# A change to a kernel

A Trainium2 kernel in Tile for eight cores. Each change is traced through the code before it is run; then its result is given, and at the end why.

## The inputs

From the reference program:

~~~python
D_MODEL = 1024
BATCH = 1
SEQ = 512
DEPTH = 2
CHUNK = 64
Q_BLOCK = 128
EPS = 1e-6
ML_HEADS = 4
ML_HD = 256
ML_W = ML_HEADS * ML_HD
ML_CONV = 4
GLA_HEADS = 4
GLA_DK = 64
GLA_DV = 128
GLA_WK = GLA_HEADS * GLA_DK
GLA_W = GLA_HEADS * GLA_DV
GLA_RANK = 16
GLA_TAU = 16.0
DSA_HEADS = 4
DSA_HD = 128
DSA_W = DSA_HEADS * DSA_HD
IDX_HEADS = 8
IDX_DIM = 64
TOPK_MAX = 256
REL_BUCKETS = 32
REL_MAX_DIST = 128
D_MIX = ML_W + GLA_W + DSA_W
COLUMN_LAYOUT = (
    ('ml_q', ML_W), ('ml_k', ML_W), ('ml_v', ML_W), ('ml_o', ML_W), ('ml_z', ML_W),
    ('ml_i', ML_HEADS), ('ml_f', ML_HEADS),
    ('gla_q', GLA_WK), ('gla_k', GLA_WK), ('gla_v', GLA_W), ('gla_a', GLA_RANK), ('gla_r', GLA_W),
    ('dsa_q', DSA_W), ('dsa_k', DSA_W), ('dsa_v', DSA_W), ('dsa_z', DSA_W),
    ('idx_q', IDX_HEADS * IDX_DIM), ('idx_k', IDX_DIM), ('idx_w', IDX_HEADS),
)
N_IN = sum(width for _, width in COLUMN_LAYOUT)
kernel_name = 'hybrid_mlstm_gla_dsa_block'
def setup_float32(seed: int = 0) -> dict:
    key = jax.random.key(0)
    ks = jax.random.split(key, 16)
    f32 = jnp.float32
    def nrm(k, shape, scale):
        return jax.random.normal(k, shape, f32) * scale
    x = nrm(ks[0], (BATCH, SEQ, D_MODEL), 1.0)
    norm_g = 1.0 + nrm(ks[1], (DEPTH, D_MODEL), 0.02)
    w_in = nrm(ks[2], (DEPTH, D_MODEL, N_IN), D_MODEL ** -0.5)
    ml_conv_w = nrm(ks[3], (DEPTH, ML_CONV, 2 * ML_W), ML_CONV ** -0.5)
    ml_conv_b = nrm(ks[4], (DEPTH, 2 * ML_W), 0.02)
    ml_b_i = nrm(ks[5], (DEPTH, ML_HEADS), 0.1)
    ml_b_f = jnp.linspace(3.0, 6.0, ML_HEADS, dtype=f32)[None, :] + nrm(ks[6], (DEPTH, ML_HEADS), 0.1)
    ml_norm_g = 1.0 + nrm(ks[7], (DEPTH, ML_W), 0.02)
    gla_w_a = nrm(ks[8], (DEPTH, GLA_RANK, GLA_WK), GLA_RANK ** -0.5)
    gla_b_a = nrm(ks[9], (DEPTH, GLA_WK), 0.02)
    gla_norm_g = 1.0 + nrm(ks[10], (DEPTH, GLA_W), 0.02)
    dsa_q_g = 1.0 + nrm(ks[11], (DEPTH, DSA_HD), 0.02)
    dsa_k_g = 1.0 + nrm(ks[12], (DEPTH, DSA_HD), 0.02)
    w_out = nrm(ks[13], (DEPTH, D_MIX, D_MODEL), D_MIX ** -0.5)
    rel_bias = nrm(ks[14], (REL_BUCKETS, DSA_HEADS), 0.2)
    return {'x': x, 'norm_g': norm_g, 'w_in': w_in, 'ml_conv_w': ml_conv_w, 'ml_conv_b': ml_conv_b,
            'ml_b_i': ml_b_i, 'ml_b_f': ml_b_f, 'ml_norm_g': ml_norm_g, 'gla_w_a': gla_w_a,
            'gla_b_a': gla_b_a, 'gla_norm_g': gla_norm_g, 'dsa_q_g': dsa_q_g, 'dsa_k_g': dsa_k_g,
            'w_out': w_out, 'rel_bias': rel_bias}
def setup_float32(seed=0):
    import zlib
    import numpy as np
    out = dict(_drawn_inputs(seed))
    spreads = {}
    factors = {'ml_conv_b': 7.647,
     'ml_b_i': 64.0,
     'ml_norm_g': 4.67,
     'gla_b_a': 8.0,
     'gla_norm_g': 7.009,
     'dsa_q_g': 8.0,
     'dsa_k_g': 8.0,
     'rel_bias': 19.316}
    for name, (base, spread) in spreads.items():
        noise = np.random.default_rng([zlib.crc32(name.encode()), seed]).standard_normal(out[name].shape)
        drawn = base * np.exp(spread * noise) if base else spread * noise
        out[name] = jnp.asarray(drawn.astype(out[name].dtype))
    for name, factor in factors.items():
        out[name] = (out[name] * factor).astype(out[name].dtype)
    return out
def setup_inputs():
    return {k: jnp.asarray(v).astype(jnp.bfloat16) for k, v in setup_float32(0).items()}
~~~

## The kernel

This version passes the check below. Parts that the changes do not touch are left out, as marked.

~~~python
import math
import numpy as np
import ml_dtypes
from concourse import mybir, bass
ACT = mybir.ActivationFunctionType
ALU = mybir.AluOpType
AX = mybir.AxisListType
bf = mybir.dt.bfloat16
f32 = mybir.dt.float32
EPS = 1e-6
G8 = [list(range(8))]
OFF = {}
_o = 0
for _n, _w in (
    ("ml_q", 1024), ("ml_k", 1024), ("ml_v", 1024), ("ml_o", 1024), ("ml_z", 1024), ("ml_i", 4), ("ml_f", 4),
    ("gla_q", 256), ("gla_k", 256), ("gla_v", 512), ("gla_a", 16), ("gla_r", 512),
    ("dsa_q", 512), ("dsa_k", 512), ("dsa_v", 512), ("dsa_z", 512), ("idx_q", 512), ("idx_k", 64), ("idx_w", 8),
):
    OFF[_n] = _o
    _o += _w
ML = dict(q=0, k=256, v=512, o=768, z=1024, i=1280, f=1281, dk=1282, dv=1410)
GD = dict(iq=0, ik=512, iw=576, gq=584, gk=648, gv=712, gr=840, ga=968, dq=984, dz=1496)
WCOLS = 2008
NR = 8
NEG = -1e30
BIGN = -1e18
def input_shard_spec():
    return {}
# ... lines 29 to 53 left out
def kernel(tc, ins, outs):
    nc = tc.nc
    V, S, P, T, SY = nc.vector, nc.scalar, nc.gpsimd, nc.tensor, nc.sync
# ... lines 57 to 65 left out
    c_trd = nc.inline_tensor(np.concatenate([tri - mid, mid, 1.0 - mid, np.ones((128, 1), np.float32)], 1).astype(np.float32), name="c_trd")
# ... lines 67 to 73 left out
    c_io = nc.inline_tensor(np.concatenate([np.tile(np.arange(8.0), (128, 1)), np.where(r < 64, -1 / 16, 1 / 16)[:, None], np.where(r < 64, np.log(0.125), 0.0)[:, None]], 1).astype(np.float32), name="c_io")
    with tc.sbuf_pool(name="sb", bufs=1) as sp, tc.psum_pool(name="ps", bufs=1) as pp, tc.tile_pool(name="dr", bufs=1, space=bass.MemoryType.DRAM) as dp:
        def mm(shape=(128, 512)):
            return pp.tile(list(shape), f32, name="mm", tag="mm", bufs=4)
        def tp(shape=(128, 512)):
            return pp.tile(list(shape), bf, name="tp", tag="tp", bufs=2)
        def ac(shape=(128, 512)):
            return pp.tile(list(shape), f32, name="ac", tag="ac", bufs=2)
        def tpf(shape=(128, 512)):
            return pp.tile(list(shape), f32, name="tpf", tag="tp", bufs=2)
        pools = [sp]
        def st(shape, dt=f32, name=None, **kw):
            return pools[-1].tile(list(shape), dt, name=name, **kw)
        keep = st
        def perm(shape, dt=f32, name=None, **kw):
            return sp.tile(list(shape), dt, name=name, **kw)
        def local(fn, nm, *a):
            with tc.sbuf_pool(name=nm, bufs=1, reuse_waits="tile") as q:
                pools.append(q)
                fn(*a)
                pools.pop()
        xs = st([128, 4, 1024], bf, "xs", tag="big")
        xv = ins["x"][0].rearrange("(n p) d -> p n d", p=128)
        idb = st([128, 128], bf, "idb")
        S.dma_start(out=idb[:], in_=c_idb[:, :])
# ... lines 99 to 111 left out
        S.dma_start(out=g0[:], in_=ins["norm_g"][0].rearrange("(k p) -> p k", p=128))
        S.dma_start(out=ohs[:], in_=c_oh[:, bass.ds(384 - hd * 128, 640)])
        S.dma_start(out=rbs[:], in_=ins["rel_bias"][:, :])
# ... lines 115 to 118 left out
        trd = st([128, 131], f32, "trd")
        aT = st([17, 512], bf, "aT")
# ... lines 121 to 129 left out
        mhalf = st([128, 4], f32, "mhalf")
        P.memset(mhalf[:], -0.5)
        W = [st([128, 8, WCOLS], bf, f"W{l}") for l in range(2)]
# ... lines 133 to 137 left out
        scr = dp.tile([128 * 2560], bf, name="scr")
        g0f = st([128, 8], f32, "g0f")
        def warm_pe(k, ps=None):
            if ps is None:
                ps = mm()
            for _ in range(k):
                T.matmul(ps[:], lhsT=wz[:, 0:128], rhs=wz[:], start=True, stop=True)
        def rsq(out, in_, n):
            P.tensor_scalar(out, in_, 1.0 / n, EPS, ALU.mult, ALU.add)
            P.tensor_tensor(out=out, in0=out, in1=mhalf[: out.shape[0], : out.shape[1]], op=ALU.pow)
        rs = st([128, 4], f32, "rs")
# ... lines 149 to 152 left out
        PE = mybir.EngineType.PE
        POOL = mybir.EngineType.Pool
        def rs_vec():
            V.tensor_scalar(hrs[:], rs[:], 0.5, None, ALU.mult)
            V.tensor_tensor(rs2[:], rs[:], rs[:], ALU.mult)
            V.tensor_scalar(rsh[:], rs2[:], 0.5, None, ALU.mult)
        def rs_small(l):
            if l == 1:
                V.tensor_reduce(ss[:], rxx_[1][:, :, :].rearrange("p r (a t) -> p t r a", a=2), AX.XY, ALU.add)
                rsq(rs[:], ss[:], 1024.0)
                rs_vec()
        def rs_bcast():
            r2 = st([128, 2, 4], bf, "rs_hl")
            rb = st([128, 2, 4, 128], bf, "rb_hl")
            V.tensor_copy(r2[:, 0, :], rs[:])
            V.tensor_tensor(r2[:, 1, :], rs[:], r2[:, 0, :], ALU.subtract)
            V.tensor_copy(rb[:], r2[:].unsqueeze(3).to_broadcast([128, 2, 4, 128]))
            return rb
        def rs_spread(ps, rb):
            for n in range(4):
                for a in range(2):
                    T.matmul(ps[:, n * 128:(n + 1) * 128], lhsT=rb[:, a, n, :], rhs=idb[:], start=a == 0, stop=a == 1)
# ... lines 175 to 182 left out
        PRE = tc.manual_schedule(engines={mybir.EngineType.DVE, mybir.EngineType.Activation})
# ... lines 184 to 186 left out
        def sq(n):
            S.activation(sqj[:], xs[:, n, :], ACT.Square, accum_out=ss[:, n:n + 1])
        pts = [pp.tile([128, 2, 512], bf, name="xt", tag=tg, bufs=nb) for tg, nb in (("mm", 4),) * 4 + (("tp", 2),) * 2 + (("ac", 2),)]
# ... lines 190 to 213 left out
        X = [xg0[:, k, :] for k in range(8)]
        Xall = xg0[:, :, :]
        def load(l, dst, src, n):
            wv = ins["w_in"][l].rearrange("(k p) c -> p k c", p=128)
            return W[l][:, :, dst:dst + n], wv[:, :, src]
        def ml_loads(l):
            def ld(nm):
                o, i = load(l, ML[nm], bass.ds(hd * 256 + OFF["ml_" + nm], 256), 256)
                SY.dma_start(out=o, in_=i)
# ... lines 223 to 248 left out
        def gd_loads(l, c, part):
            def small(o, i):
                SY.dma_start(out=o, in_=i)
            def head(nm, col, n):
                o, i = load(l, GD[nm], bass.ds(hd * n + OFF[col], n), n)
                SY.dma_start(out=o, in_=i)
            if part == 0:
                c.wa = perm([17, 128], bf, f"wa{l}")
                c.small = perm([128, 4], bf, f"gsm{l}")
                c.ikk = sp.tile([128, 8, 128], bf, name=f"ikk{l}", tag=f"ikk{l}")
                o, i = load(l, GD["iw"], slice(OFF["idx_w"], OFF["idx_w"] + 8), 8)
                wv = ins["w_in"][l].rearrange("(k p) c -> p k c", p=128)[:, :, OFF["idx_k"]:OFF["idx_k"] + 64]
                for a in range(2):
                    SY.dma_start(out=c.ikk[:, :, a * 64:(a + 1) * 64], in_=wv)
                SY.dma_start(out=o, in_=i)
                for a in range(2):
                    o, i = load(l, a * 256, slice(OFF["idx_q"] + a * 256, OFF["idx_q"] + a * 256 + 256), 256)
                    SY.dma_start(out=o, in_=i)
            elif part == 1:
                head("gv", "gla_v", 128)
                head("gr", "gla_r", 128)
            elif part == 2:
                head("gq", "gla_q", 64)
                head("gk", "gla_k", 64)
            elif part == 5:
                o, i = load(l, GD["ga"], slice(OFF["gla_a"], OFF["gla_a"] + 16), 16)
                small(o, i)
                for a in range(2):
                    small(c.wa[0:16, a * 64:(a + 1) * 64], ins["gla_w_a"][l][:, bass.ds(hd * 64, 64)])
                    small(c.wa[16:17, a * 64:(a + 1) * 64], ins["gla_b_a"][l:l + 1, bass.ds(hd * 64, 64)])
                small(c.small[:, 1:2], ins["gla_norm_g"][l][bass.ds(hd * 128, 128)].unsqueeze(1))
                small(c.small[:, 2:3], ins["dsa_q_g"][l].unsqueeze(1))
                small(c.small[:, 3:4], ins["dsa_k_g"][l].unsqueeze(1))
            else:
                nm = "q" if part == 3 else "z"
                o, i = load(l, GD["d" + nm], slice(OFF["dsa_" + nm], OFF["dsa_" + nm] + 512), 512)
                SY.dma_start(out=o, in_=i)
        def wo_loads(l):
            cs = bass.ds(pid * 128, 128)
            w = ins["w_out"][l]
            for a in range(2):
                SY.dma_start(out=wo[-1][:, 8 * a:8 * a + 8, :], in_=w[1024 * a:1024 * a + 1024, cs].rearrange("(k p) c -> p k c", p=128))
        def proj(c, w, ct):
            ps = mm()
            for k in range(8):
                T.matmul(ps[:], lhsT=w[:, k, ct * 128:(ct + 1) * 128], rhs=X[k], start=k == 0, stop=k == 7)
            pre = st([128, 515], bf, f"pre{ct}")
            V.memset(pre[:, 0:3], 0.0)
            V.tensor_tensor(pre[:, 3:515], ps[:], rbc[:], ALU.mult)
            c.pres[ct] = pre
# ... lines 299 to 323 left out
            def pb_(n):
                pb = mm()
                for k in range(8):
                    T.matmul(pb[:, 0:258], lhsT=X[k][:, n * 128:(n + 1) * 128], rhs=w[:, k, 1024:1282], start=k == 0, stop=k == 7)
                V.tensor_scalar(c.ifc[:, :, n], pb[:, 256:258], rs[:, n:n + 1], None, ALU.mult)
                tz = st([128, 256], f32, "tz", tag="tz", bufs=2)
                S.activation(tz[:], pb[:, 0:256], ACT.Tanh, scale=hrs[:, n:n + 1])
                V.scalar_tensor_tensor(c.zz[:, n, :], tz[:], 1.0, pb[:, 0:256], ALU.add, ALU.mult)
# ... lines 332 to 368 left out
            def conv_fin(ct):
                cv = c.cv[ct]
                th = st([128, 512], f32, "th", tag="th", bufs=2)
                S.activation(th[:], cv[:], ACT.Tanh, scale=0.5)
                qk = st([128, 512], bf, f"qk{ct}")
                V.scalar_tensor_tensor(qk[:], th[:], 1.0, cv[:], ALU.add, ALU.mult)
                c.qk[ct] = qk
# ... lines 376 to 387 left out
            def pa_(n):
                pa = mm()
                for k in range(8):
                    T.matmul(pa[:], lhsT=X[k][:, n * 128:(n + 1) * 128], rhs=w[:, k, 512:1024], start=k == 0, stop=k == 7)
                S.activation(c.vt[:, n, 0:256], pa[:, 0:256], ACT.Copy, scale=rs[:, n:n + 1])
                S.activation(c.to[:, n, :], pa[:, 256:512], ACT.Tanh, scale=hrs[:, n:n + 1])
# ... lines 394 to 411 left out
            def gate1():
                lf = c.lf
                Fp = tpf((128, 4))
                T.matmul(Fp[:], lhsT=trif, rhs=lf[:, 0:4], start=True, stop=False)
                T.matmul(Fp[:], lhsT=onesf[:], rhs=lf[:, 4:8], start=False, stop=True)
                V.tensor_copy(Fs[:], Fp[:])
                V.tensor_tensor(a[:], li[:], Fs[:], ALU.subtract)
                V.tensor_copy(ab[:], a[:].unsqueeze(2).to_broadcast([128, 4, 128]))
# ... lines 420 to 464 left out
        def ml_e(c):
            c.E = []
            for i in range(4):
                n = 512 - 128 * i
                E = st([128, n], f32, f"E{i}", tag=f"E{i}")
# ... lines 470 to 474 left out
        def ml_qk(c, i):
            n = 512 - 128 * i
            ps = mm()
            for d in range(2):
                T.matmul(ps[:, 0:n], lhsT=c.qk[2 + d][:, i * 128:(i + 1) * 128], rhs=c.qk[d][:, i * 128:], start=d == 0, stop=d == 1)
            wt = st([128, n], bf, f"Wt{i}")
            V.scalar_tensor_tensor(wt[:], ps[:, 0:n], 1.0 / 64.0, c.E[i][:], ALU.mult, ALU.mult)
            c.Wt.append(wt)
        def ml3_init(c):
            c.w4 = st([128, 4, 256], f32, "w4", tag="w4")
            c.den = st([128, 4], f32, "den", tag="den")
            c.ssr = st([128, 4], f32, "ssr", tag="ssr")
            c.junk = st([128, 256], bf, "junk", tag="junk")
            c.junk2 = st([128, 256], bf, "junk2", tag="junk2")
            c.t2 = st([128, 4], f32, "t2", tag="t2")
            c.nd = st([128, 4, 128], bf, "nd", tag="nd")
            c.yb = st([128, 4, 256], bf, "yb", tag="yb")
# ... lines 492 to 527 left out
        def gd1(l, c):
            w = W[l]
            c.xo = keep([128, 8, 128], bf, "xo")
            rs_small(l)
            ikk = c.ikk
            c.iqT = iqT = keep([128, 8, 128], bf, "iqT")
            P.memset(iqT[:], 0.0)
            V.tensor_copy(c.xo[:], Xall[:, :, bass.ds(hd * 128, 128)])
            c.ro = keep([128, 2], f32, "ro")
            V.tensor_copy(c.ro[:, 0:1], rs[:, bass.ds(hd, 1)])
            V.tensor_copy(c.ro[:, 1:2], hrs[:, bass.ds(hd, 1)])
            c.epr = epr = keep([128, 1], f32, "epr")
            V.tensor_scalar(epr[:], c.ro[:, 0:1], c.ro[:, 0:1], 1.0 / EPS, ALU.mult, ALU.mult)
            V.reciprocal(epr[:], epr[:])
            ps = mm()
            for k in range(8):
                T.matmul(ps[:], lhsT=ikk[:, k, :], rhs=X[k], start=k == 0, stop=k == 7)
            c.ikT = ikT = keep([128, 512], bf, "ikT")
            V.tensor_copy(ikT[:], ps[:])
            c.rb = rs_bcast()
            pw = ac((128, 8))
            for k in range(8):
                T.matmul(pw[:], lhsT=c.xo[:, k, :], rhs=w[:, k, GD["iw"]:GD["iw"] + 8], start=k == 0, stop=k == 7)
            c.aiw = aiw = keep([128, 8], f32, "aiw")
            c.sgn = sgn = keep([128, 8], bf, "sgn")
            S.activation(aiw[:], pw[:], ACT.Abs)
            S.activation(sgn[:], pw[:], ACT.Sign)
            if l == 0:
                br = ac()
                for h in range(4):
                    ps = (tpf, tpf, ac, mm)[h]()
                    T.matmul(ps[:], lhsT=rb128[:, h, :], rhs=ohs[:, 0:512], start=True, stop=True)
                    S.activation(bsb[:, h, 0:512], ps[:], ACT.Copy)
                    T.matmul(br[:, h * 128:(h + 1) * 128], lhsT=rb128[:, h, :], rhs=ohs[:, 512:640], start=True, stop=True)
                S.activation(bsb[:, :, 512:640], br[:].rearrange("p (a b) -> p a b", a=4), ACT.Copy)
        def bias_stores(part):
            if part == 0:
                SY.dma_start(out=scr[:].rearrange("(p f) -> p f", p=128), in_=bsb[:].rearrange("p a b -> p (a b)"))
                return
            skew = scr[127:127 + 128 * 2559].rearrange("(p f) -> p f", f=2559)
            for h in range(4):
                SY.dma_start(out=biasT[:, h, :], in_=skew[:, h * 640:h * 640 + 512])
        def bis(c, i, jf):
            s, cnt, xx, ux = c.s, c.cnt, c.xx, c.ux
            if i == 0:
                V.tensor_scalar(jf[:], s[:], 2.0 ** (NR - 1), 0.0, ALU.is_ge, ALU.add, accum_out=cnt[:, 0:1])
                V.tensor_scalar(xx[:, 1:2], cnt[:, 0:1], 127.5, 0.5, ALU.is_ge, ALU.add)
            else:
                V.scalar_tensor_tensor(jf[:], s[:], 2.0 ** (i - NR), xx[:, i:i + 1].to_broadcast([128, 512]), ALU.mult, ALU.is_ge, accum_out=cnt[:, i:i + 1])
                V.tensor_scalar(ux[:, i:i + 1], xx[:, i:i + 1], 2.0, 0.5 if i < NR - 1 else 1.0, ALU.mult, ALU.subtract)
                V.scalar_tensor_tensor(xx[:, i + 1:i + 2], cnt[:, i:i + 1], 127.5, ux[:, i:i + 1], ALU.is_ge, ALU.add)
        CUT = 6
        def gd2(l, c):
            w = W[l]
            iqT, ikT, aiw, sgn = c.iqT, c.ikT, c.aiw, c.sgn
            dsg = st([128, 8, 128], bf, "dsg")
            V.tensor_tensor(dsg[:], idb[:].unsqueeze(1).to_broadcast([128, 8, 128]), sgn[:].unsqueeze(2).to_broadcast([128, 8, 128]), ALU.mult)
            for q2 in range(2):
                ps = mm((128, 256))
                for q in range(2):
                    for k in range(8):
# ... lines 589 to 594 left out
            def score(h):
                ps = mm()
                T.matmul(ps[:], lhsT=iqT[:, h, :], rhs=ikT[:], start=True, stop=True)
                rh = st([128, 512], bf, "rh", tag="rh", bufs=4)
                if h % 2 == 0:
                    S.activation(rh[:], ps[:], ACT.Relu, scale=aiw[:, h:h + 1])
                else:
                    V.tensor_scalar(rh[:], ps[:], 0.0, aiw[:, h:h + 1], ALU.max, ALU.mult)
                rhs_[h] = rh
            at = st([128, 4, 16], bf, "at")
            score(0)
            score(1)
            pr = ac()
            rs_spread(pr, c.rb)
            score(2)
            radm = st([128, 512], f32, "radm")
            V.tensor_tensor(radm[:], pr[:], admT[:, 512:1024], ALU.mult)
            sc = ac()
            pga = tpf((128, 64))
            for h in range(8):
                T.matmul(sc[:], lhsT=dsg[:, h, :], rhs=rhs_[h][:], start=h == 0, stop=h == 7)
                if h + 3 < 8:
                    score(h + 3)
            for n in range(4):
                for k in range(8):
                    T.matmul(pga[:, n * 16:(n + 1) * 16], lhsT=X[k][:, n * 128:(n + 1) * 128], rhs=w[:, k, GD["ga"]:GD["ga"] + 16], start=k == 0, stop=k == 7)
            for n in range(4):
                S.activation(at[:, n, :], pga[:, n * 16:(n + 1) * 16], ACT.Copy, scale=rs[:, n:n + 1])
            sm = st([128, 512], f32, "sm", tag="sm")
            q = st([128, 8], f32, "qst")
            V.scalar_tensor_tensor(sm[:], sc[:], 1.0, radm[:], ALU.mult, ALU.mult, accum_out=q[:, 0:1])
            sn = st([128, 512], f32, "sn")
            P.tensor_tensor(out=sn[:], in0=sm[:], in1=admT[:, 0:512], op=ALU.add)
            V.tensor_scalar(q[:, 1:2], q[:, 0:1], rowc[:, 0:1], None, ALU.mult)
            c.jf = jf = keep([128, 512], bf, "jf")
            V.scalar_tensor_tensor(jf[:], sm[:], q[:, 1:2], zer[:].to_broadcast([128, 512]), ALU.add, ALU.max, accum_out=q[:, 2:3])
            V.tensor_scalar(q[:, 3:4], q[:, 1:2], 0.0, rowc[:, 1:2], ALU.max, ALU.mult)
            V.tensor_tensor(q[:, 4:5], q[:, 3:4], q[:, 2:3], ALU.subtract)
            c.s = s = keep([128, 512], f32, "sk")
            V.tensor_scalar(q[:, 6:7], q[:, 4:5], rowc[:, 3:4], 1e-12, ALU.mult, ALU.max)
            V.scalar_tensor_tensor(q[:, 5:6], q[:, 4:5], rowc[:, 2:3], q[:, 1:2], ALU.mult, ALU.add)
            V.reciprocal(q[:, 7:8], q[:, 6:7])
            V.tensor_scalar(s[:], sn[:], q[:, 5:6], q[:, 7:8], ALU.add, ALU.mult)
            c.smf = smf = keep([128, 4], f32, "smf")
            gqk = st([128, 1], f32, "gqk")
            P.tensor_copy(smf[:, 1:4], c.small[:, 1:4])
            P.tensor_scalar(gqk[:], smf[:, 2:3], smf[:, 3:4], 128.0 ** -0.5, ALU.mult, ALU.mult)
            c.uu = uu = keep([128, 512], f32, "uu")
            P.tensor_scalar(uu[:], s[:], -1.0, 2.0 ** NR + 1.0, ALU.mult, ALU.add)
            c.cnt = keep([128, NR], f32, "cnt")
            c.xx = keep([128, NR + 1], f32, "xx")
            c.ux = keep([128, NR], f32, "ux")
            c.gv = keep([128, 4, 128], bf, "gv")
            c.rr = keep([128, 4, 128], f32, "rr")
            c.tr = keep([128, 4, 128], f32, "tr")
            def vr(n):
                ps = (ac, ac, mm, tpf)[n]()
                for k in range(8):
                    T.matmul(ps[:, 0:256], lhsT=X[k][:, n * 128:(n + 1) * 128], rhs=w[:, k, GD["gv"]:GD["gv"] + 256], start=k == 0, stop=k == 7)
                return ps
            def vr_out(n, ps):
                S.activation(c.gv[:, n, :], ps[:, 0:128], ACT.Copy, scale=rs2[:, n:n + 1])
                S.activation(c.tr[:, n, :], ps[:, 128:256], ACT.Tanh, scale=hrs[:, n:n + 1])
                S.activation(c.rr[:, n, :], ps[:, 128:256], ACT.Copy)
            pat = tp()
            for n in range(4):
                T.transpose(pat[0:16, n * 128:(n + 1) * 128], at[:, n, :], idb[:])
            S.activation(aT[0:16, :], pat[0:16, :], ACT.Copy)
            pg = mm()
            pq = mm()
            def qkp(ks):
                for k in ks:
                    T.matmul(pq[:], lhsT=w[:, k, GD["gq"]:GD["gq"] + 128], rhs=X[k], start=k == 0, stop=k == 7)
            qkp(range(4))
            for n in range(4):
                T.matmul(pg[:, n * 128:(n + 1) * 128], lhsT=aT[:, n * 128:(n + 1) * 128], rhs=c.wa[:], start=True, stop=True)
            qkp(range(4, 8))
            e1 = st([128, 512], f32, "e1")
            la = st([128, 512], f32, "la")
            S.activation(e1[:], pg[:], ACT.Abs)
            S.activation(e1[:], e1[:], ACT.Exp, scale=-1.0)
            S.activation(la[:], pg[:], ACT.Relu, scale=-1.0)
            S.activation(e1[:], e1[:], ACT.Ln, bias=1.0)
            P.tensor_tensor(out=la[:], in0=la[:], in1=e1[:], op=ALU.add)
            pqc = st([128, 4, 128], f32, "pqc", tag="ju")
            S.activation(pqc[:].rearrange("p a b -> p (a b)"), pq[:], ACT.Copy)
            pq_ = mm()
            for k in range(8):
                T.matmul(pq_[:], lhsT=c.xo[:, k, :], rhs=w[:, k, GD["dq"]:GD["dq"] + 512], start=k == 0, stop=k == 7)
            qss = st([128, 4], f32, "qss")
            jg = st([128, 128], bf, "jg")
            for h in range(4):
                S.activation(jg[:], pq_[:, h * 128:(h + 1) * 128], ACT.Square, accum_out=qss[:, h:h + 1])
            v = [vr(0), vr(1)]
            dps = [mm((128, 2, 131)) for _ in range(2)]
            for n in range(4):
                T.matmul(dps[n // 2][:, n % 2, :], lhsT=la[:, n * 128:(n + 1) * 128], rhs=trd[:], start=True, stop=True)
            v += [vr(2), vr(3)]
            c.v, c.vr_out = v, vr_out
            vr_out(0, v[0])
            P.tensor_scalar(qss[:], qss[:], 1.0 / 128.0, c.epr[:], ALU.mult, ALU.add)
            P.tensor_tensor(out=qss[:], in0=qss[:], in1=mhalf[:], op=ALU.pow)
            Ex = st([128, 4, 128], f32, "Ex")
            c.pe = pe_ = keep([128, 2, 4], f32, "pe_")
            for a in range(2):
                S.activation(Ex[:, 2 * a:2 * a + 2, :], dps[a][:, :, 0:128], ACT.Exp, scale=io8[:, 8:9], bias=io8[:, 9:10])
            P.tensor_scalar(Ex[:], Ex[:], math.exp(80.0), math.exp(-80.0), ALU.min, ALU.max)
            for a in range(2):
                b = slice(2 * a, 2 * a + 2)
                S.activation(pe_[0:64, 0, b], dps[a][0:64, :, 128], ACT.Exp, scale=-1.0 / 16)
                S.activation(pe_[64:128, 0, b], dps[a][64:128, :, 129], ACT.Exp, scale=-1.0 / 16)
                S.activation(pe_[:, 1, b], dps[a][:, :, 130], ACT.Exp, scale=-1.0 / 16)
            c.qkI = qkI = keep([128, 4, 128], bf, "qkI")
            P.tensor_tensor(out=qkI[:], in0=pqc[:], in1=Ex[:], op=ALU.mult)
            c.qkB = qkB = keep([128, 4, 128], bf, "qkB")
            P.tensor_tensor(out=qkB[:], in0=qkI[:], in1=pe_[:, 0, :].unsqueeze(2).to_broadcast([128, 4, 128]), op=ALU.mult)
            vr_out(1, v[1])
            qn = st([128, 4, 128], bf, "qn")
            pt = tp()
            for h in range(4):
                S.activation(qn[:, h, :], pq_[:, h * 128:(h + 1) * 128], ACT.Copy, scale=qss[:, h:h + 1])
                T.transpose(pt[:, h * 128:(h + 1) * 128], qn[:, h, :], idb[:])
            pk = mm()
            T.matmul(pk[0:64, :], lhsT=idb[64:128, 64:128], rhs=qkI[64:128, :, :], start=True, stop=True)
            c.kI = kI = keep([64, 4, 128], bf, "kI")
            S.activation(kI[:].rearrange("p a b -> p (a b)"), pk[0:64, :], ACT.Copy)
            c.qT = keep([128, 4, 128], bf, "qT")
            S.activation(c.qT[:].rearrange("p a b -> p (a b)"), pt[:], ACT.Copy, scale=gqk[:])
            c.pz = pz = ac()
            for k in range(8):
                T.matmul(pz[:], lhsT=c.xo[:, k, :], rhs=w[:, k, GD["dz"]:GD["dz"] + 512], start=k == 0, stop=k == 7)
            c.A = A = ac()
            for n in range(4):
                T.matmul(A[:, n * 128:(n + 1) * 128], lhsT=kI[:, n, :], rhs=qkI[0:64, n, :], start=True, stop=True)
            c.ptb = ptb = tp()
            for n in range(4):
                T.transpose(ptb[:, n * 64:(n + 1) * 64], qkB[64:128, n, :], idb[64:128, 64:128])
            c.kBt = kBt = keep([128, 4, 64], bf, "kBt")
            S.activation(kBt[:].rearrange("p a b -> p (a b)"), ptb[:, 0:256], ACT.Copy)
            for i in range(CUT):
                bis(c, i, jf)
        def gd3(l, c, kvr):
            pz = c.pz
            s, uu, gv, rr, tr, smf, qkI, qkB, pe_ = c.s, c.uu, c.gv, c.rr, c.tr, c.smf, c.qkI, c.qkB, c.pe
            L = []
            def logits(h):
                ps = mm()
                L.append(ps)
                T.matmul(ps[:], lhsT=c.qT[:, h, :], rhs=kvr[:, h, 0:512], start=True, stop=False)
                T.matmul(ps[:], lhsT=idb[:], rhs=biasT[:, h, :], start=False, stop=False)
            vr_out, v, A, kBt = c.vr_out, c.v, c.A, c.kBt
            vr_out(2, v[2])
            vr_out(3, v[3])
            sps = tpf()
            for n in range(3):
                T.matmul(sps[0:64, n * 128:(n + 1) * 128], lhsT=kBt[:, n, :], rhs=gv[:, n, :], start=True, stop=True)
            Sf = st([64, 3, 128], f32, "Sf")
            sft = st([64, 128], f32, "sft")
            S.activation(Sf[:].rearrange("p a b -> p (a b)"), sps[0:64, 0:384], ACT.Copy)
            for h in range(4):
                logits(h)
# ... lines 756 to 759 left out
            P.tensor_tensor(out=rr[:], in0=rr[:], in1=tr[:], op=ALU.add)
            jf = c.jf
            for i in range(CUT, NR):
                bis(c, i, jf)
            zd = st([128, 512], f32, "zd", tag="sm")
            cc8 = st([128, 4], f32, "cc8")
            ju = st([128, 512], f32, "ju", tag="ju")
            base = c.xx[:, NR:NR + 1]
            V.tensor_scalar(jf[:], s[:], base, 0.0, ALU.is_ge, ALU.add, accum_out=cc8[:, 0:1])
            V.scalar_tensor_tensor(ju[:], s[:], base, uu[:], ALU.is_ge, ALU.mult)
            AT = st([128, 4, 128], bf, "AT")
            V.tensor_tensor(AT[:], A[:].rearrange("p (a b) -> p a b", a=4), trif.unsqueeze(1).to_broadcast([128, 4, 128]), ALU.mult)
            Sb = st([64, 3, 128], bf, "Sb")
            S.activation(Sb[:].rearrange("p a b -> p (a b)"), Sf[:].rearrange("p a b -> p (a b)"), ACT.Copy)
            tzd = st([128, 512], f32, "tzd")
            S.activation(tzd[:], pz[:], ACT.Tanh, scale=c.ro[:, 1:2])
# ... lines 776 to 791 left out
            PT = [st([128, 512], bf, f"PT{h}") for h in range(4)]
# ... lines 793 to 806 left out
            def mx(h):
                V.tensor_reduce(nmx[:, h:h + 1], L[h][:], AX.X, ALU.max, negate=True)
            def ex(h):
                S.activation(Pm[h][:], L[h][:], ACT.Exp, bias=nmx[:, h:h + 1], accum_out=smx[:, h:h + 1])
            def trp(h):
                pts[h] = tp()
                for n in range(4):
                    T.transpose(pts[h][:, n * 128:(n + 1) * 128], Pm[h][:, n * 128:(n + 1) * 128], idb[:])
            def cpt(h):
                V.tensor_copy(PT[h][:], pts[h][:])
            def pv(h):
                if h % 2 == 0:
                    po.append((ac, mm)[h // 2]((128, 256)))
                for n in range(4):
                    T.matmul(po[h // 2][:, (h % 2) * 128:(h % 2) * 128 + 128], lhsT=PT[h][:, n * 128:(n + 1) * 128], rhs=kvr[:, h, 512 + n * 128:640 + n * 128], start=n == 0, stop=n == 3)
            def cfs(a, b):
                V.reciprocal(cf[:, a:b], smx[:, a:b])
                V.tensor_scalar(cf[:, a:b], cf[:, a:b], c.ro[:, 1:2], None, ALU.mult)
            def ydh(h):
                V.scalar_tensor_tensor(yd[:, h, :], po[h // 2][:, (h % 2) * 128:(h % 2) * 128 + 128], cf[:, h:h + 1], zd[:, h * 128:(h + 1) * 128], ALU.mult, ALU.mult)
# ... lines 827 to 830 left out
            ptg = pp.tile([128, 512], bf, name="ptg", tag="mm", bufs=4)
            ptz = pp.tile([128, 512], bf, name="ptz", tag="mm", bufs=4)
# ... lines 833 to 860 left out
        admT = st([128, 1024], bf, "admT")
        rowc = st([128, 4], f32, "rowc")
        io8 = st([128, 10], f32, "io8")
        x1 = st([128, 2, 512], bf, "x1", tag="x1")
        def gather(dst, src, body=None):
            with tc.collective(replica_groups=G8, shared_outs=[dst[:]], sems=1) as cc:
                inc = cc.remote_dma_broadcast_einops(dst[:], src, remote_sem=cc.sems[0], repeat="R p f -> S p R f")
                if body is not None:
                    body()
                cc.wait_inc(cc.sems[0], inc, acquire=[dst[:]])
        def const_loads(a):
            if a == 0:
                SY.dma_start(out=admT[:], in_=c_adm[bass.ds(hd * 128, 128), :])
                SY.dma_start(out=rowc[:], in_=c_row[bass.ds(hd * 128, 128), :])
            else:
                SY.dma_start(out=trm[:], in_=c_tri[:, :])
                SY.dma_start(out=io8[:], in_=c_io[:, :])
                SY.dma_start(out=gown[:], in_=ins["norm_g"][1][bass.ds(pid * 128, 128)].unsqueeze(1))
        gate = st([128, 2], bf, "gate")
        def after(dst):
            SY.dma_start(out=gate[0:1, 0:1], in_=dst[0:1, 0, 0:1])
        ctx = [[None, Ctx()], [None, Ctx()]]
        rxx_ = []
        GE = {mybir.EngineType.DVE, mybir.EngineType.Activation}
        for l in range(2):
# ... lines 886 to 890 left out
            with tc.collective(replica_groups=G8, shared_outs=[kvr[:], yA[:], yB[:]], sems=3) as cc:
                def send(i):
                    dst, src = ((kvr, kvs), (yA, ysA), (yB, ysB))[i]
                    return cc.remote_dma_broadcast_einops(dst[:], src[:], remote_sem=cc.sems[i], repeat="R p f -> S p R f")
                def recv(i):
                    cc.wait_inc(cc.sems[i], incs[i], acquire=[(kvr, yA, yB)[i][:]])
                incs = [0, 0, 0]
                def ml_arm():
# ... lines 899 to 901 left out
                    def send_a():
                        incs[1] = send(1)
# ... lines 904 to 906 left out
                    if l == 0:
                        SY.dma_start(out=gate[0:1, 0:1], in_=m.pres[2][0:1, 0:1])
                        ctx[1][0] = ml_loads(1)
                    else:
                        after(rxx_[0])
                    wo_loads(l)
                    recv(0)
                def gd_arm():
                    gd1(l, c)
                    incs[0] = send(0)
                    if l == 0:
                        gd_loads(0, c, 3)
                        bias_stores(0)
                        gd_loads(0, c, 4)
                        bias_stores(1)
                    gd2(l, c)
                    recv(0)
                    if l == 0:
                        wo_loads(0)
                        after(kvr)
                        for part in (0, 5, 3):
                            gd_loads(1, ctx[1][1], part)
                    gd3(l, c, kvr)
                    incs[1] = send(1)
                    gd4(l, c, kvr)
                    incs[2] = send(2)
                    warm_pe((8, 8)[l])
                with tc.If(pid < 4) as cond:
                    if l == 0:
                        ctx[0][0] = ml_loads(0)
                        const_loads(1)
                    local(ml_arm, f"ml_{l}")
                with cond.Else():
                    if l == 0:
                        gd_loads(0, c, 0)
                        const_loads(0)
                        gd_loads(0, c, 5)
                        gd_loads(0, c, 2)
                        gd_loads(0, c, 1)
                        SY.dma_start(out=trd[:], in_=c_trd[:, :])
                        const_loads(1)
                    else:
                        after(rxx_[0])
                        for part in (2, 1, 4):
                            gd_loads(1, c, part)
                        wo_loads(1)
                    with tc.manual_schedule(engines=GE):
# ... lines 954 to 958 left out
            if l == 0:
# ... lines 960 to 1005 left out
                X = [rxx[:, k, :] for k in range(8)]
                Xall = rxx[:, :, :]
            else:
# ... lines 1009 to 1029 left out
                with tc.collective(replica_groups=G8, shared_outs=[fin[0], fin[1]], sems=2) as cc:
# ... lines 1031 to 1044 left out
                    for q in range(2):
                        cc.wait_inc(cc.sems[q], incs[q], acquire=[fin[q]])
                for q in range(2):
                    for n in (2 * q, 2 * q + 1):
# ... lines 1049 to 1055 left out
~~~

## The check

Each version is built for the chip and then run in the instruction-level simulator with its race detector on. The run must end, and the outputs must be finite and agree with the reference within bounds. A version can fail by a data race, a semaphore race, a deadlock, NaN or inf, wrong values, a read of memory that it has not written, or a refusal by the build. The simulator fills memory that was never written with NaN and refuses most reads of bytes that still belong to an earlier tile. Tile gives a tile its slot at its first write; tiles of one tag take their slots in the order in which the code first writes them, while other ready work may be reordered; a deadlock over slots is found when the kernel is built.

## Change 1, to the kernel above

~~~diff
--- before.py
+++ after.py
@@ -260,6 +260,8 @@
                 wv = ins["w_in"][l].rearrange("(k p) c -> p k c", p=128)[:, :, OFF["idx_k"]:OFF["idx_k"] + 64]
                 for a in range(2):
                     SY.dma_start(out=c.ikk[:, :, a * 64:(a + 1) * 64], in_=wv)
+                o2, i2 = load(l, GD["ga"], slice(OFF["gla_a"], OFF["gla_a"] + 16), 16)
+                SY.dma_start(out=o2, in_=i2)
                 SY.dma_start(out=o, in_=i)
                 for a in range(2):
                     o, i = load(l, a * 256, slice(OFF["idx_q"] + a * 256, OFF["idx_q"] + a * 256 + 256), 256)
@@ -271,11 +273,10 @@
                 head("gq", "gla_q", 64)
                 head("gk", "gla_k", 64)
             elif part == 5:
-                o, i = load(l, GD["ga"], slice(OFF["gla_a"], OFF["gla_a"] + 16), 16)
-                small(o, i)
                 for a in range(2):
                     small(c.wa[0:16, a * 64:(a + 1) * 64], ins["gla_w_a"][l][:, bass.ds(hd * 64, 64)])
                     small(c.wa[16:17, a * 64:(a + 1) * 64], ins["gla_b_a"][l:l + 1, bass.ds(hd * 64, 64)])
+            elif part == 6:
                 small(c.small[:, 1:2], ins["gla_norm_g"][l][bass.ds(hd * 128, 128)].unsqueeze(1))
                 small(c.small[:, 2:3], ins["dsa_q_g"][l].unsqueeze(1))
                 small(c.small[:, 3:4], ins["dsa_k_g"][l].unsqueeze(1))
@@ -539,6 +540,8 @@
             c.epr = epr = keep([128, 1], f32, "epr")
             V.tensor_scalar(epr[:], c.ro[:, 0:1], c.ro[:, 0:1], 1.0 / EPS, ALU.mult, ALU.mult)
             V.reciprocal(epr[:], epr[:])
+            if l == 0:
+                warm_pe(4)
             ps = mm()
             for k in range(8):
                 T.matmul(ps[:], lhsT=ikk[:, k, :], rhs=X[k], start=k == 0, stop=k == 7)
@@ -552,10 +555,17 @@
             c.sgn = sgn = keep([128, 8], bf, "sgn")
             S.activation(aiw[:], pw[:], ACT.Abs)
             S.activation(sgn[:], pw[:], ACT.Sign)
+            c.at = at = keep([128, 4, 16], bf, "at")
+            pga = tpf((128, 64))
+            for n in range(4):
+                for k in range(8):
+                    T.matmul(pga[:, n * 16:(n + 1) * 16], lhsT=X[k][:, n * 128:(n + 1) * 128], rhs=w[:, k, GD["ga"]:GD["ga"] + 16], start=k == 0, stop=k == 7)
+            for n in range(4):
+                S.activation(at[:, n, :], pga[:, n * 16:(n + 1) * 16], ACT.Copy, scale=rs[:, n:n + 1])
             if l == 0:
                 br = ac()
                 for h in range(4):
-                    ps = (tpf, tpf, ac, mm)[h]()
+                    ps = (tpf, ac, mm, mm)[h]()
                     T.matmul(ps[:], lhsT=rb128[:, h, :], rhs=ohs[:, 0:512], start=True, stop=True)
                     S.activation(bsb[:, h, 0:512], ps[:], ACT.Copy)
                     T.matmul(br[:, h * 128:(h + 1) * 128], lhsT=rb128[:, h, :], rhs=ohs[:, 512:640], start=True, stop=True)
@@ -576,7 +586,7 @@
                 V.scalar_tensor_tensor(jf[:], s[:], 2.0 ** (i - NR), xx[:, i:i + 1].to_broadcast([128, 512]), ALU.mult, ALU.is_ge, accum_out=cnt[:, i:i + 1])
                 V.tensor_scalar(ux[:, i:i + 1], xx[:, i:i + 1], 2.0, 0.5 if i < NR - 1 else 1.0, ALU.mult, ALU.subtract)
                 V.scalar_tensor_tensor(xx[:, i + 1:i + 2], cnt[:, i:i + 1], 127.5, ux[:, i:i + 1], ALU.is_ge, ALU.add)
-        CUT = 6
+        CUT = 8
         def gd2(l, c):
             w = W[l]
             iqT, ikT, aiw, sgn = c.iqT, c.ikT, c.aiw, c.sgn
@@ -601,25 +611,32 @@
                 else:
                     V.tensor_scalar(rh[:], ps[:], 0.0, aiw[:, h:h + 1], ALU.max, ALU.mult)
                 rhs_[h] = rh
-            at = st([128, 4, 16], bf, "at")
+            pat = tp()
+            for n in range(4):
+                T.transpose(pat[0:16, n * 128:(n + 1) * 128], c.at[:, n, :], idb[:])
+            S.activation(aT[0:16, :], pat[0:16, :], ACT.Copy)
+            e1 = st([128, 512], f32, "e1")
+            la = st([128, 512], f32, "la")
             score(0)
             score(1)
-            pr = ac()
-            rs_spread(pr, c.rb)
+            pg = tpf()
+            for n in range(4):
+                T.matmul(pg[:, n * 128:(n + 1) * 128], lhsT=aT[:, n * 128:(n + 1) * 128], rhs=c.wa[:], start=True, stop=True)
+            S.activation(e1[:], pg[:], ACT.Abs)
             score(2)
+            S.activation(la[:], pg[:], ACT.Relu, scale=-1.0)
             radm = st([128, 512], f32, "radm")
-            V.tensor_tensor(radm[:], pr[:], admT[:, 512:1024], ALU.mult)
             sc = ac()
-            pga = tpf((128, 64))
             for h in range(8):
                 T.matmul(sc[:], lhsT=dsg[:, h, :], rhs=rhs_[h][:], start=h == 0, stop=h == 7)
                 if h + 3 < 8:
                     score(h + 3)
-            for n in range(4):
-                for k in range(8):
-                    T.matmul(pga[:, n * 16:(n + 1) * 16], lhsT=X[k][:, n * 128:(n + 1) * 128], rhs=w[:, k, GD["ga"]:GD["ga"] + 16], start=k == 0, stop=k == 7)
-            for n in range(4):
-                S.activation(at[:, n, :], pga[:, n * 16:(n + 1) * 16], ACT.Copy, scale=rs[:, n:n + 1])
+                if h == 1:
+                    pr = ac()
+                    rs_spread(pr, c.rb)
+                    V.tensor_tensor(radm[:], pr[:], admT[:, 512:1024], ALU.mult)
+                    S.activation(e1[:], e1[:], ACT.Exp, scale=-1.0)
+            S.activation(e1[:], e1[:], ACT.Ln, bias=1.0)
             sm = st([128, 512], f32, "sm", tag="sm")
             q = st([128, 8], f32, "qst")
             V.scalar_tensor_tensor(sm[:], sc[:], 1.0, radm[:], ALU.mult, ALU.mult, accum_out=q[:, 0:1])
@@ -635,10 +652,7 @@
             V.scalar_tensor_tensor(q[:, 5:6], q[:, 4:5], rowc[:, 2:3], q[:, 1:2], ALU.mult, ALU.add)
             V.reciprocal(q[:, 7:8], q[:, 6:7])
             V.tensor_scalar(s[:], sn[:], q[:, 5:6], q[:, 7:8], ALU.add, ALU.mult)
-            c.smf = smf = keep([128, 4], f32, "smf")
-            gqk = st([128, 1], f32, "gqk")
-            P.tensor_copy(smf[:, 1:4], c.small[:, 1:4])
-            P.tensor_scalar(gqk[:], smf[:, 2:3], smf[:, 3:4], 128.0 ** -0.5, ALU.mult, ALU.mult)
+            P.tensor_tensor(out=la[:], in0=la[:], in1=e1[:], op=ALU.add)
             c.uu = uu = keep([128, 512], f32, "uu")
             P.tensor_scalar(uu[:], s[:], -1.0, 2.0 ** NR + 1.0, ALU.mult, ALU.add)
             c.cnt = keep([128, NR], f32, "cnt")
@@ -656,28 +670,23 @@
                 S.activation(c.gv[:, n, :], ps[:, 0:128], ACT.Copy, scale=rs2[:, n:n + 1])
                 S.activation(c.tr[:, n, :], ps[:, 128:256], ACT.Tanh, scale=hrs[:, n:n + 1])
                 S.activation(c.rr[:, n, :], ps[:, 128:256], ACT.Copy)
-            pat = tp()
-            for n in range(4):
-                T.transpose(pat[0:16, n * 128:(n + 1) * 128], at[:, n, :], idb[:])
-            S.activation(aT[0:16, :], pat[0:16, :], ACT.Copy)
-            pg = mm()
             pq = mm()
-            def qkp(ks):
-                for k in ks:
-                    T.matmul(pq[:], lhsT=w[:, k, GD["gq"]:GD["gq"] + 128], rhs=X[k], start=k == 0, stop=k == 7)
-            qkp(range(4))
-            for n in range(4):
-                T.matmul(pg[:, n * 128:(n + 1) * 128], lhsT=aT[:, n * 128:(n + 1) * 128], rhs=c.wa[:], start=True, stop=True)
-            qkp(range(4, 8))
-            e1 = st([128, 512], f32, "e1")
-            la = st([128, 512], f32, "la")
-            S.activation(e1[:], pg[:], ACT.Abs)
-            S.activation(e1[:], e1[:], ACT.Exp, scale=-1.0)
-            S.activation(la[:], pg[:], ACT.Relu, scale=-1.0)
-            S.activation(e1[:], e1[:], ACT.Ln, bias=1.0)
-            P.tensor_tensor(out=la[:], in0=la[:], in1=e1[:], op=ALU.add)
-            pqc = st([128, 4, 128], f32, "pqc", tag="ju")
+            for k in range(8):
+                T.matmul(pq[:], lhsT=w[:, k, GD["gq"]:GD["gq"] + 128], rhs=X[k], start=k == 0, stop=k == 7)
+            pqc = st([128, 4, 128], f32, "pqc")
             S.activation(pqc[:].rearrange("p a b -> p (a b)"), pq[:], ACT.Copy)
+            dps = [mm((128, 2, 131)) for _ in range(2)]
+            for n in range(4):
+                T.matmul(dps[n // 2][:, n % 2, :], lhsT=la[:, n * 128:(n + 1) * 128], rhs=trd[:], start=True, stop=True)
+            Ex = st([128, 4, 128], f32, "Ex")
+            c.pe = pe_ = keep([128, 2, 4], f32, "pe_")
+            for a in range(2):
+                S.activation(Ex[:, 2 * a:2 * a + 2, :], dps[a][:, :, 0:128], ACT.Exp, scale=io8[:, 8:9], bias=io8[:, 9:10])
+            for a in range(2):
+                b = slice(2 * a, 2 * a + 2)
+                S.activation(pe_[0:64, 0, b], dps[a][0:64, :, 128], ACT.Exp, scale=-1.0 / 16)
+                S.activation(pe_[64:128, 0, b], dps[a][64:128, :, 129], ACT.Exp, scale=-1.0 / 16)
+                S.activation(pe_[:, 1, b], dps[a][:, :, 130], ACT.Exp, scale=-1.0 / 16)
             pq_ = mm()
             for k in range(8):
                 T.matmul(pq_[:], lhsT=c.xo[:, k, :], rhs=w[:, k, GD["dq"]:GD["dq"] + 512], start=k == 0, stop=k == 7)
@@ -685,53 +694,50 @@
             jg = st([128, 128], bf, "jg")
             for h in range(4):
                 S.activation(jg[:], pq_[:, h * 128:(h + 1) * 128], ACT.Square, accum_out=qss[:, h:h + 1])
-            v = [vr(0), vr(1)]
-            dps = [mm((128, 2, 131)) for _ in range(2)]
-            for n in range(4):
-                T.matmul(dps[n // 2][:, n % 2, :], lhsT=la[:, n * 128:(n + 1) * 128], rhs=trd[:], start=True, stop=True)
-            v += [vr(2), vr(3)]
-            c.v, c.vr_out = v, vr_out
-            vr_out(0, v[0])
-            P.tensor_scalar(qss[:], qss[:], 1.0 / 128.0, c.epr[:], ALU.mult, ALU.add)
-            P.tensor_tensor(out=qss[:], in0=qss[:], in1=mhalf[:], op=ALU.pow)
-            Ex = st([128, 4, 128], f32, "Ex")
-            c.pe = pe_ = keep([128, 2, 4], f32, "pe_")
-            for a in range(2):
-                S.activation(Ex[:, 2 * a:2 * a + 2, :], dps[a][:, :, 0:128], ACT.Exp, scale=io8[:, 8:9], bias=io8[:, 9:10])
-            P.tensor_scalar(Ex[:], Ex[:], math.exp(80.0), math.exp(-80.0), ALU.min, ALU.max)
-            for a in range(2):
-                b = slice(2 * a, 2 * a + 2)
-                S.activation(pe_[0:64, 0, b], dps[a][0:64, :, 128], ACT.Exp, scale=-1.0 / 16)
-                S.activation(pe_[64:128, 0, b], dps[a][64:128, :, 129], ACT.Exp, scale=-1.0 / 16)
-                S.activation(pe_[:, 1, b], dps[a][:, :, 130], ACT.Exp, scale=-1.0 / 16)
+            for i in range(4):
+                bis(c, i, jf)
+            V.tensor_scalar(Ex[:], Ex[:], math.exp(80.0), math.exp(-80.0), ALU.min, ALU.max)
             c.qkI = qkI = keep([128, 4, 128], bf, "qkI")
             P.tensor_tensor(out=qkI[:], in0=pqc[:], in1=Ex[:], op=ALU.mult)
             c.qkB = qkB = keep([128, 4, 128], bf, "qkB")
             P.tensor_tensor(out=qkB[:], in0=qkI[:], in1=pe_[:, 0, :].unsqueeze(2).to_broadcast([128, 4, 128]), op=ALU.mult)
+            P.tensor_scalar(qss[:], qss[:], 1.0 / 128.0, c.epr[:], ALU.mult, ALU.add)
+            P.tensor_tensor(out=qss[:], in0=qss[:], in1=mhalf[:], op=ALU.pow)
+            c.smf = smf = keep([128, 4], f32, "smf")
+            gqk = st([128, 1], f32, "gqk")
+            P.tensor_copy(smf[:, 1:4], c.small[:, 1:4])
+            P.tensor_scalar(gqk[:], smf[:, 2:3], smf[:, 3:4], 128.0 ** -0.5, ALU.mult, ALU.mult)
+            v = [vr(0), vr(1)]
+            vr_out(0, v[0])
             vr_out(1, v[1])
-            qn = st([128, 4, 128], bf, "qn")
-            pt = tp()
-            for h in range(4):
-                S.activation(qn[:, h, :], pq_[:, h * 128:(h + 1) * 128], ACT.Copy, scale=qss[:, h:h + 1])
-                T.transpose(pt[:, h * 128:(h + 1) * 128], qn[:, h, :], idb[:])
             pk = mm()
             T.matmul(pk[0:64, :], lhsT=idb[64:128, 64:128], rhs=qkI[64:128, :, :], start=True, stop=True)
             c.kI = kI = keep([64, 4, 128], bf, "kI")
             S.activation(kI[:].rearrange("p a b -> p (a b)"), pk[0:64, :], ACT.Copy)
+            v += [vr(2)]
+            c.A = A = ac()
+            for n in range(4):
+                T.matmul(A[:, n * 128:(n + 1) * 128], lhsT=kI[:, n, :], rhs=qkI[0:64, n, :], start=True, stop=True)
+            c.ptb = ptb = pp.tile([128, 512], bf, name="ptb", tag="mm", bufs=4)
+            for n in range(4):
+                T.transpose(ptb[:, n * 64:(n + 1) * 64], qkB[64:128, n, :], idb[64:128, 64:128])
+            qn = st([128, 4, 128], bf, "qn")
+            for h in range(4):
+                S.activation(qn[:, h, :], pq_[:, h * 128:(h + 1) * 128], ACT.Copy, scale=qss[:, h:h + 1])
+            c.kBt = kBt = keep([128, 4, 64], bf, "kBt")
+            S.activation(kBt[:].rearrange("p a b -> p (a b)"), ptb[:, 0:256], ACT.Copy)
+            v += [vr(3)]
+            c.v, c.vr_out = v, vr_out
+            pt = tp()
+            for h in range(4):
+                T.transpose(pt[:, h * 128:(h + 1) * 128], qn[:, h, :], idb[:])
             c.qT = keep([128, 4, 128], bf, "qT")
+            vr_out(2, v[2])
             S.activation(c.qT[:].rearrange("p a b -> p (a b)"), pt[:], ACT.Copy, scale=gqk[:])
             c.pz = pz = ac()
             for k in range(8):
                 T.matmul(pz[:], lhsT=c.xo[:, k, :], rhs=w[:, k, GD["dz"]:GD["dz"] + 512], start=k == 0, stop=k == 7)
-            c.A = A = ac()
-            for n in range(4):
-                T.matmul(A[:, n * 128:(n + 1) * 128], lhsT=kI[:, n, :], rhs=qkI[0:64, n, :], start=True, stop=True)
-            c.ptb = ptb = tp()
-            for n in range(4):
-                T.transpose(ptb[:, n * 64:(n + 1) * 64], qkB[64:128, n, :], idb[64:128, 64:128])
-            c.kBt = kBt = keep([128, 4, 64], bf, "kBt")
-            S.activation(kBt[:].rearrange("p a b -> p (a b)"), ptb[:, 0:256], ACT.Copy)
-            for i in range(CUT):
+            for i in range(4, CUT):
                 bis(c, i, jf)
         def gd3(l, c, kvr):
             pz = c.pz
@@ -743,7 +749,6 @@
                 T.matmul(ps[:], lhsT=c.qT[:, h, :], rhs=kvr[:, h, 0:512], start=True, stop=False)
                 T.matmul(ps[:], lhsT=idb[:], rhs=biasT[:, h, :], start=False, stop=False)
             vr_out, v, A, kBt = c.vr_out, c.v, c.A, c.kBt
-            vr_out(2, v[2])
             vr_out(3, v[3])
             sps = tpf()
             for n in range(3):
@@ -763,7 +768,7 @@
                 bis(c, i, jf)
             zd = st([128, 512], f32, "zd", tag="sm")
             cc8 = st([128, 4], f32, "cc8")
-            ju = st([128, 512], f32, "ju", tag="ju")
+            ju = st([128, 512], f32, "ju")
             base = c.xx[:, NR:NR + 1]
             V.tensor_scalar(jf[:], s[:], base, 0.0, ALU.is_ge, ALU.add, accum_out=cc8[:, 0:1])
             V.scalar_tensor_tensor(ju[:], s[:], base, uu[:], ALU.is_ge, ALU.mult)
@@ -877,6 +882,8 @@
                 SY.dma_start(out=io8[:], in_=c_io[:, :])
                 SY.dma_start(out=gown[:], in_=ins["norm_g"][1][bass.ds(pid * 128, 128)].unsqueeze(1))
         gate = st([128, 2], bf, "gate")
+        gatef = st([1, 1], f32, "gatef")
+        tiny = st([1, 1], bf, "tiny")
         def after(dst):
             SY.dma_start(out=gate[0:1, 0:1], in_=dst[0:1, 0, 0:1])
         ctx = [[None, Ctx()], [None, Ctx()]]
@@ -913,18 +920,25 @@
                     recv(0)
                 def gd_arm():
                     gd1(l, c)
-                    incs[0] = send(0)
                     if l == 0:
                         gd_loads(0, c, 3)
                         bias_stores(0)
-                        gd_loads(0, c, 4)
-                        bias_stores(1)
+                        SY.dma_start(out=trd[:], in_=c_trd[:, :])
+                        gd_loads(0, c, 1)
+                        const_loads(1)
+                        gd_loads(0, c, 6)
+                    col = GD["dq"] if l == 0 else GD["gr"]
+                    P.tensor_copy(tiny[:], W[l][0:1, 0, col:col + 1])
+                    incs[0] = send(0)
                     gd2(l, c)
                     recv(0)
                     if l == 0:
+                        SY.dma_start(out=gatef[:], in_=c.s[0:1, 0:1])
+                        gd_loads(0, c, 4)
+                        bias_stores(1)
                         wo_loads(0)
                         after(kvr)
-                        for part in (0, 5, 3):
+                        for part in (0, 5, 6):
                             gd_loads(1, ctx[1][1], part)
                     gd3(l, c, kvr)
                     incs[1] = send(1)
@@ -939,15 +953,12 @@
                 with cond.Else():
                     if l == 0:
                         gd_loads(0, c, 0)
+                        gd_loads(0, c, 5)
                         const_loads(0)
-                        gd_loads(0, c, 5)
                         gd_loads(0, c, 2)
-                        gd_loads(0, c, 1)
-                        SY.dma_start(out=trd[:], in_=c_trd[:, :])
-                        const_loads(1)
                     else:
                         after(rxx_[0])
-                        for part in (2, 1, 4):
+                        for part in (2, 3, 1, 4):
                             gd_loads(1, c, part)
                         wo_loads(1)
                     with tc.manual_schedule(engines=GE):
~~~

### Trace

1. Hunks in diff order.
 - `gd_loads` part 0: adds a load of the `ga` columns (968..984) of `W[l]`. Part 5 keeps only `c.wa`. New part 6 takes `c.small[:, 1:4]`.
 - `gd1`: `warm_pe(4)` at l=0 (one `mm` tile); `at` and `pga` (tag `tp`) move here; the bias tiles become `(tpf, ac, mm, mm)`.
 - `CUT` 6 to 8.
 - `gd2`: `pat`, `pg`, `e1`, `la`, `pr`, `dps`, `Ex`, `vr`, `A`, `ptb` reordered; `pg` goes to tag `tp`, `ptb` to tag `mm`; the clip of `Ex` goes to VectorE; `pqc` loses tag `ju`.
 - `gd3`: `vr_out(2)` leaves; `ju` loses its tag.
 - New `gatef` [1,1] f32 and `tiny` [1,1] bf16.
 - `gd_arm`: the l=0 loads are reordered. Parts 1, 6, `trd` and `const_loads(1)` follow `gd1`; part 4 and `bias_stores(1)` follow `gd2`; l=1 gets parts 0, 5, 6 there. The Else block gives l=0 parts 0, 5, 2 and l=1 parts 2, 3, 1, 4.

2. Part 0: does the new load disturb `o, i`? It uses `o2, i2`, so `SY.dma_start(out=o, in_=i)` still stores the `iw` columns 576..584. The shape [128, 8, 16] matches `wv[:, :, src]`. `c.wa` is made in part 0, ahead of part 5 in both layers.

3. `pga` in `gd1` reads `W[l]` columns 968..984. At l=0 part 0 is called in Else before the arm; at l=1 it was called inside layer 0's arm. Both writes precede the read in code order. Its scale `rs` follows `rs_small(l)`.

4. Slots of `gd1` at l=0. Tag `tp` (2): `pga`, then h=0. Tag `ac` (2): `pw`, `br`, then h=1, which needs the slot of `pw`. `pw` is read by `ACT.Abs` and `ACT.Sign`, both earlier in ScalarE order than the h=1 copy. The `mm` tag takes warm, ikT's `ps`, h=2 and h=3, with readers in order. No cycle is visible.

5. `gd2`, tag `tp`: `pat`, `pg`, `vr(3)`, `pt`, then gd3's `sps`. `vr(3)` needs `pat` (read by the `aT` copy), `pt` needs `pg` (read by Abs and Relu), and `sps` needs `pt`, which is read by the `qT` copy in `gd2`. Every reader stands earlier than the first write that needs its slot.

6. Tag `ac`: `sc` is first written at h=0 and `pr` after h=1; then `vr(0)`, `vr(1)`, `A`, `pz`. `vr(0)` waits for the `radm` read of `pr`, `vr(1)` for the `sm` read of `sc`, `A` for `vr_out(0)`, `pz` for `vr_out(1)`. Every reader stands earlier than the writer that needs its slot.

7. Tag `mm` after the scores: `pq`, two `dps`, `pq_`, `pk`, `vr(2)`, `ptb`. `pk` needs `pq`, freed by the `pqc` copy; `vr(2)` and `ptb` need the two `dps`, freed by the Exp reads of `Ex` and `pe_`. Whether a left-out gd3 line reads `c.ptb` again cannot be told.

8. `rh` has four slots: `score(4)` at h=1 overwrites `rhs_[0]`, whose matmul was issued at h=0. `score(7)` at h=4 overwrites `rhs_[3]`, consumed at h=3. `radm` is written in VectorE order between `score(3)` and `score(5)`, before `sm` reads it.

9. Operands. `V.tensor_scalar(Ex[:], ...)` is SBUF to SBUF with immediates. `P.tensor_copy(tiny[:], W[l][0:1, 0, col:col + 1])` is SBUF only, and the Trainium skill (GPSIMD Engine Reference) forbids GpSimd PSUM. At l=0 its column is `dq`, loaded by part 3 above it; at l=1 it is `gr`, loaded by part 1. `gatef` and `c.s` are both f32, so the DMA does not cast.

10. `CUT` = 8: `bis` runs i=0..3 after the Squares and `range(4, CUT)` = 4..7 at the end; gd3's `range(CUT, NR)` = `range(8, 8)` is empty. Each of the eight rounds runs once, and `xx[:, 8:9]` is written by i=7 before `base` reads it.

11. Moved loads, one by one, at l=0, each against its first reader. `trd` is loaded after `gd1` and read by the `dps` matmuls in `gd2`. `io8` (`const_loads(1)`) is loaded there too and read by the Exp of `Ex`. `gv`/`gr` (part 1) come before `vr`. `small` (part 6) comes before the `smf` copy. `gq`/`gk` (part 2) come in Else. `dq` (part 3) comes before `pq_`. `biasT` (`bias_stores(1)`) is read only in gd3's `logits`. These close by code order.

12. That leaves `dz`, part 4. Who writes `W[0]` columns 1496..2008 before their first read? The reader is the unchanged block in `gd2`: `T.matmul(pz[:], lhsT=c.xo[:, k, :], rhs=w[:, k, GD["dz"]:GD["dz"] + 512], ...)`, with k = 0, 4, 7 reading bytes 2992..4016 of row k. In `gd_arm` the order at l=0 is now `gd2(l, c)`, `recv(0)`, the `gatef` DMA, and only then `gd_loads(0, c, 4)`. The removed line stood before `gd2`.

13. Could another load fill those columns? On cores 4..7 the other parts end lower: `dq` covers 984..1496, `gr` 840..968, `ga` 968..984, `iq` 0..512. `ml_loads(0)` runs only under `pid < 4`, and its printed offsets end at 1282 + 256 = 1538 anyway. Lines 133 to 137 after the allocation of `W` are left out; no printed line fills `dz`, and even a fill there would give no weights, hence a wrong `pz`.

14. Could dependency tracking put the load first? Dependencies follow code order, so the matmul precedes the DMA and the later load becomes a write after a read: it waits for the `pz` matmuls. The `gatef` line also makes the load wait in code for `c.s`. So this is an ordered read ahead of the first write, not a race. At l=1 part 4 is called in Else before the arm, so only layer 0 is struck.

15. Consequence: the `pz` matmuls read unwritten `W[0]` bytes, NaN in the simulator. `tzd` takes its Tanh in gd3, so if the matmuls ran, the bad values would go on toward the DSA output through `zd`.

16. Weighing: slots, ranks and operands close on the printed lines; no deadlock was found. The `dz` read before part 4 is certain on every schedule for cores 4..7 in layer 0. The forecast is that the version fails with a read of never-written memory in the `pz` matmuls.

Verdict before the run: it reads memory that it has not written, or goes out of bounds (chance of passing: 4 in 100).

### Result

The version read memory that it had not written, or went out of bounds.

~~~text
concourse.bass_interp.WorkerFailure: Worker process crashed during simulation: 5 (exit code 1), 6 (exit code 1), 8 (exit code 1)
Worker 5 raised RuntimeError: Attempt to read data for sbuf tensor W0_146 (id: 26) accessed memory that's uninitialized
(The other workers' errors are in this exception's `raised`, and on stderr.)
~~~

## Trying a fix

Step 12 found this fault: `W0_146`, which worker 5's message names, is `W[0]`, whose `dz` columns 1496..2008 the `pz` matmuls read before `gd_loads(0, c, 4)`. The repair issues part 4 after part 6, ahead of `gd2`; `gatef` and `bias_stores(1)` stay late.

~~~diff
--- before.py
+++ after.py
@@ -928,4 +928,5 @@
                         const_loads(1)
                         gd_loads(0, c, 6)
+                        gd_loads(0, c, 4)
                     col = GD["dq"] if l == 0 else GD["gr"]
                     P.tensor_copy(tiny[:], W[l][0:1, 0, col:col + 1])
@@ -935,5 +936,4 @@
                     if l == 0:
                         SY.dma_start(out=gatef[:], in_=c.s[0:1, 0:1])
-                        gd_loads(0, c, 4)
                         bias_stores(1)
                         wo_loads(0)
~~~

Part 4 now precedes `gd2` in code, so the `pz` matmuls wait for its DMA. Its columns are disjoint from the other parts, and no tile is added, so slots and space stay as built; the failing version already reached simulation. `biasT` is still loaded before `logits`. The remaining risk is a later fault in `gd3` or in layer 1 that the crash hid, likely only through a left-out line. Chance of passing: 87 in 100.

The patched version passed the check.

The run confirms that part 4 ahead of `gd2` supplies the `pz` matmuls with their weights; the patched version was not run on a chip. It cures the fault. Part 4 gives up its wait behind the `gatef` DMA, while `bias_stores(1)` keeps it. By the code, a gated load inside `gd2`, once `s` is written and before `pz`, would serve too. The two hunks passed together, so neither is proven alone.

## Why change 1 failed

The rule that decides the case is the check's own: a read needs an earlier write. A chip would be harmed: it would multiply whatever bytes lay there, and `tzd` would carry the wrong result on. In the kernel before change 1, `gd_loads(0, c, 4)` stood ahead of `gd2(l, c)`.

The trace in hindsight. The forecast was right. Step 12 decided it, by asking who writes the `dz` columns before `pz`; step 14 rightly made it an ordered read, not a race. Step 13 left open the lines left out after `W`; the result settles that they do not fill all of these columns.

To carry over. When weight loads are moved later past a function call, list every column range the callee reads and check that each range's load still precedes its first reader in code order.
